# A change to a kernel

A Trainium2 kernel in raw Bass. Each change is traced through the code before it is run; then its result is given, and at the end why.

## The inputs

From the reference program:

~~~python
D_MODEL = 1024
BATCH = 1
SEQ = 512
DEPTH = 1
N_ATTN_HEADS = 8
HEAD_DIM = 64
ATTN_WIDTH = N_ATTN_HEADS * HEAD_DIM
N_CONV_GROUPS = 8
CONV_GROUP_DIM = 64
CONV_WIDTH = N_CONV_GROUPS * CONV_GROUP_DIM
CONV_KSIZE = 3
D_FF = 2816
Q_BLOCK = 128
N_SUBLAYERS = 3
N_MOD = 3
EPS = 1e-6
FFN_RES_WEIGHT = 0.5
MIX_IN_WIDTH = 3 * CONV_WIDTH + 3 * ATTN_WIDTH + 2 * D_MODEL
CHUNK = 64
PLE_DIM = 256
GMLP_GROUPS = 8
GMLP_GROUP_DIM = 128
GMLP_WIDTH = GMLP_GROUPS * GMLP_GROUP_DIM
GMLP_BLOCK = 128
FOX_HEADS = 16
FOX_HEAD_DIM = 64
FOX_WIDTH = FOX_HEADS * FOX_HEAD_DIM
CONV_WIDTH_2 = 3
N_BRANCH = 2
IN_COLS = 2 * GMLP_WIDTH + 3 * FOX_WIDTH + FOX_HEADS + N_BRANCH * D_MODEL
_drawn_inputs = setup_inputs
def setup_inputs(seed=0):
    out = dict(first_inputs(seed))
    for name, value in second_inputs(seed + 1).items():
        if name != "x":
            out[name + "_2"] = value
    return out
def setup_inputs(seed=0):
    import zlib
    import numpy as np
    out = dict(_drawn_inputs(seed))
    spreads = {}
    factors = {'norm1_g': 8.0,
     'norm2_g': 6.278,
     'b_merge': 8.0,
     'norm3_g': 45.82,
     'norm_mix_g_2': 4.313,
     'gmlp_ln_g_2': 8.0,
     'gmlp_ln_b_2': 8.0,
     'norm_ffn_g_2': 12.215,
     'conv_b_2': 12.459,
     'norm_ple_g_2': 200.0,
     'norm_final_g_2': 22.534,
     'gmlp_b_s_2': 3.014,
     'p_2': 8.0,
     'w_ple_2': 8.0,
     'w_ple_gate_2': 8.0}
    for name, (base, spread) in spreads.items():
        noise = np.random.default_rng([zlib.crc32(name.encode()), seed]).standard_normal(out[name].shape)
        drawn = base * np.exp(spread * noise) if base else spread * noise
        out[name] = __import__('jax').numpy.asarray(drawn.astype(out[name].dtype))
    for name, factor in factors.items():
        out[name] = (out[name] * factor).astype(out[name].dtype)
    return out
~~~

## The kernel

This version passes the check below. Parts that the changes do not touch are left out, as marked.

~~~python
from collections import deque
from contextlib import ExitStack
import numpy as np
from concourse import mybir
ACT = mybir.ActivationFunctionType
ALU = mybir.AluOpType
F32 = mybir.dt.float32
F32R = mybir.dt.float32r
BF16 = mybir.dt.bfloat16
P = 128
T = 512
D = 1024
ND = D // P
NFF = 22
HALF = NFF // 2
NB = T // P
EPS = 1e-6
# ... lines 18 to 24 stand in the diff
NVEC = 0
# ... lines 26 to 31 left out
    VEC[_name] = NVEC
# ... lines 33 to 35 left out
BOTH = (0, 1)
class Signal:
    def __init__(self, handle):
        self.handle, self.n, self.at = handle, 0, {}
    def inc(self, *keys, by=1):
        self.n += by
        for key in keys:
            assert self.at.get(key, self.n) == self.n, key
            self.at[key] = self.n
        return self.handle, by
# ... lines 46 to 50 left out
    def wait_ge(self, signal, key):
        if self.counting:
            return
        value = signal.at[key]
        if self.seen.get(id(signal), 0) < value:
            self.seen[id(signal)] = value
            self.engine.wait_ge(signal.handle, value)
# ... lines 58 to 69 left out
    def next(self):
        b = self.ids[self.i % len(self.ids)]
        self.i += 1
        return b
def halves_of(half):
    return BOTH if half is None else (half,)
def columns(half):
    return FULL if half is None else HALVES[half]
def chunks(name, n=ND, col=0):
    return [(k, name, col + P * k) for k in range(n)]
def mod_col(s, n, d):
# ... lines 81 to 91 stand in the diff
def weight_stream(io):
# ... lines 93 to 99 left out
    def some_ada():
        if left:
            ada(left.pop(0))
    def ffn_tiles(tag, w_gu, w_dn, first=0, between=lambda: None):
        for h in range(2):
            for m in range(HALF * h, HALF * (h + 1)):
# ... lines 106 to 112 stand in the diff
                between()
    first = deque(FIRST_COLS)
    for x in FIRST_STREAM:
        if x == "a":
            ada(first.popleft())
        elif x == "pt":
            weight(x, io["pt"])
        elif x[:3] == "ple":
# ... lines 121 to 131 stand in the diff
            some_ada()
# ... lines 133 to 168 left out
    out, due, done, last = [], float(skip), 0, 24 * n_tiles
    def matmul():
        nonlocal done
        if done and done % 24 == 0:
            out.append(("end", done // 24 - 1))
        if done < last:
            out.append(("mm", done))
        done += 1
# ... lines 177 to 231 left out
    out, later, when = [], deque(), {}
# ... lines 233 to 253 left out
    out, later = [], deque()
# ... lines 255 to 279 left out
def block_kernel(nc, io):
    ctx = ExitStack()
    base = (nc.sbuf_base + 63) // 64 * 64
    def sb(name, shape, dt, at):
        return nc.alloc_sbuf_tensor_at(name, shape, dt, offset=base + at)
# ... lines 285 to 292 stand in the diff
    def const(name, shape, dt):
        nonlocal cat
        n = 2 if dt == BF16 else 4
        for s in shape[1:]:
            n *= s
        t = sb(name, shape, dt, cat)
        cat += (n + 31) // 32 * 32
        return t
    vecs = const("vecs_t", [P, NVEC], F32)
# ... lines 302 to 304 left out
    gfold = const("gfold_t", [P, ND], F32)
    ident = const("ident_t", [P, P], F32)
    ident_b = const("ident_b", [P, P], BF16)
    mask_b = const("mask_b", [P, P], BF16)
    mask1_b = const("mask1_b", [P, P], BF16)
    ones = const("ones_t", [P, 1], F32)
# ... lines 311 to 316 stand in the diff
    inv2 = const("inv2_t", [P, NB], F32)
    b_f = const("b_f_t", [16, 1], F32)
# ... lines 319 to 325 left out
    late = cat
    negone = const("negone_t", [P, P], F32)
# ... lines 328 to 334 stand in the diff
    sq = [ar(f"sq{i}", [P, T], F32, 64 + 2 * i) for i in range(2)]
    sq2 = [ar(f"sqb{i}", [P, T], F32, 76 + 2 * i) for i in range(2)]
    ssq = [ar("ssq0", [P, T], F32, 68), ar("ssq1", [P, T], F32, 74)]
    u0 = [ar(f"u0_{i}", [P, T // 2], F32, 70 + i) for i in range(4)]
    ple_s = [ar(f"ple_s{i}", [P, ND // 2, T], F32, 56 + 14 * i) for i in range(2)]
    bs_all = ar("bs_all", [P, ND, P], F32, 56)
    ws_s = ar("ws_s", [P, ND, P], F32, 70)
# ... lines 342 to 349 stand in the diff
    act_lo = ar("act_lo", [P, HALF, T], F32R, 22)
# ... lines 351 to 399 left out
    bank = [ctx.enter_context(nc.psum_tensor(f"bank{i}", [P, T], F32)) for i in range(8)]
    ncs = nc.dram_tensor("ncs_scratch", [16, T], F32, kind="Internal").ap()
    ple_d = nc.dram_tensor("ple_scratch", [P, ND, T], F32, kind="Internal").ap()
    e_d = nc.dram_tensor("e_scratch", [P, ND, P], F32, kind="Internal").ap()
    signals = []
    def signal(name):
        signals.append(Signal(ctx.enter_context(nc.semaphore(name))))
        return signals[-1]
    def f32(ap):
        return ap.bitcast(F32)
    def vec(name, i):
        c = VEC[name] + i
        return vecs[:, c:c + 1]
    stream = weight_stream(io)
    names = [x[1] for x in stream if x[0] == "w"]
    split_index = {name: j for j, name in enumerate(names)}
# ... lines 416 to 428 stand in the diff
    raw_before, split_place, split_before = {}, {}, {}
# ... lines 430 to 453 left out
    def raw_landed(i):
        return s_raw[raw_place(i)]
    s_w_hi, s_w_lo, s_ada = signal("s_w_hi"), signal("s_w_lo"), signal("s_ada")
# ... lines 457 to 463 stand in the diff
    s_out = signal("s_out")
    BANK = {}
    s_const, s_ident, s_mask, s_tri = signal("s_const"), signal("s_ident"), signal("s_mask"), signal("s_tri")
    s_ws_mask, s_e = signal("s_ws_mask"), signal("s_e")
# ... lines 468 to 473 stand in the diff
    s_kl_zero = signal("s_kl_zero")
    s_v_act, s_v_dve = signal("s_v_act"), signal("s_v_dve")
# ... lines 476 to 487 left out
    def x_ready(stage, d):
        return (s_x[d // 2], 0) if stage == "n0" else (s_res, (stage, d, 0))
    def ssq_done(stage, d):
        return s_ssq_dve if stage == "n0" or d == ND - 1 else s_ssq_pool
# ... lines 492 to 500 left out
    ob_x = Operand(ob_hi, ob_lo, lambda k, h: (s_o_hi, ("b", k)), lambda k, h: (s_o_lo, ("b", k)))
# ... lines 502 to 507 stand in the diff
    mix2_scalar, scalar_when = mix2_scalar_order(mix2_events)
    mix2_vector = mix2_vector_order(mix2_events, scalar_when)
    A0, A1, A2, AO = 4, 5, 6, 7
    COL = {0: (A0, 0, 0), 1: (A1, 0, 512), 3: (A1, 384, 896), 2: (A2, 0, 1024)}
# ... lines 512 to 519 left out
        if stage in ("n1", "n3", "n5"):
# ... lines 521 to 524 left out
    first_tiles = {"n1": ("m12", "m16", "m13", "m17"), "n2": ("2g0", "2u0", "2g1", "2u1"),
                   "n3": ("n16", "n24", "n17", "n25"), "n4": ("3g0", "3u0", "3g1", "3u1"),
                   "n5": ("pg0", "pg1", "pg2", "pg3")}
    def conv_step(j):
        return divmod(3 * (j % 4) + 2 - j // 4, 3)
    def tensor_program(e, counting):
        q = Waits(e, counting)
        frees = {b: [] for b in range(8)}
        def open_bank(b):
            for s, key in frees[b]:
                q.wait_ge(s, key)
        def one(b, piece, part, x, half, start, stop, done=()):
# ... lines 537 to 549 left out
        def single(b, key, pieces, x, half=None, tail=0, used=()):
# ... lines 551 to 563 left out
        def some(gen, n):
            for _ in range(n):
                next(gen, None)
# ... lines 567 to 570 left out
            def chunk(k, half=None):
                for b, name in zip(bs, tiles):
                    for part in (0, 2, 1):
                        end = k == ND - 1 and part == 1
                        done = [(name, None), ("used", name)] if end and half != 0 else ()
                        one(b, (k, name, P * k), part, x, half, k == 0 and part == 0 and half != 1, end, done)
                if k == ND - 1 and half != 0:
                    for b, name in zip(bs, tiles):
                        BANK[name, None] = b
                        frees[b] = freed(name)
# ... lines 581 to 586 left out
        def natural(key, tiles, x, ids, freed):
# ... lines 588 to 591 left out
            for j, name in enumerate(tiles):
                for y in range(2):
                    k = 2 * j + y
                    for i, b in enumerate(bs):
                        for part in (0, 2, 1):
# ... lines 597 to 603 left out
                            if part == 1 and y == 1 and (i == NB - 1 or j == len(tiles) - 1):
                                done = [((key, i), None)] if j == len(tiles) - 1 else []
                                m.then_inc(*s_out.inc(*done, *([("used", name)] if i == NB - 1 else [])))
            for i, b in enumerate(bs):
                frees[b] = freed(i)
        def sums(stage, half, fold):
# ... lines 610 to 624 stand in the diff
            b = 6 + half
            q.wait_ge(s_ident, 0)
# ... lines 627 to 631 left out
        def boundary(stage, x, banks, freed, fold=False):
# ... lines 633 to 637 left out
            def second():
                for d, key, pieces, used in last:
                    b = banks.next()
# ... lines 641 to 661 stand in the diff
            for k in range(ND):
                chunk(k, 1)
        def ffn(tag, stage, x, banks, freed, beside=None):
# ... lines 665 to 710 left out
        def qk_freed(ph, base_q):
            def freed(name):
                j = int(name[1:])
# ... lines 714 to 755 stand in the diff
# ... lines 756 to 772 left out
        used = [BANK[n, None] for n in first_tiles["n1"]]
# ... lines 774 to 829 left out
        banks = Banks(range(4))
# ... lines 831 to 842 left out
        banks = Banks(range(8))
# ... lines 844 to 846 left out
        banks = Banks(range(6))
# ... lines 848 to 857 left out
        used = [BANK[n, None] for n in first_tiles["n3"]]
# ... lines 859 to 869 left out
        frees[b] = [(s_f, 0)]
# ... lines 871 to 914 left out
        banks = Banks(range(4))
# ... lines 916 to 945 left out
        banks = Banks(range(6))
# ... lines 947 to 972 left out
    def scalar_program(e, counting):
        q = Waits(e, counting)
        sq_prev = [[[[], []], [[], []]] for _ in range(2)]
        ssq_prev = [[], []]
        done = {"split": 0}
        def psum(key, half=None):
# ... lines 979 to 983 left out
        def split_hi():
            j = done["split"]
            name = names[j]
            i = stream_index[name]
            q.wait_ge(raw_landed(i), i)
            if split_before[name]:
                q.wait_ge(s_out, ("used", split_before[name]))
            e.activation(hi_of(name), raw_of(i), ACT.Copy).then_inc(*s_w_hi.inc(name))
            done["split"] = j + 1
# ... lines 993 to 995 left out
        def stat(stage, d, half=None, fold=False, pumped=None):
            c = columns(half)
            if pumped and d == ND - 2:
# ... lines 999 to 1005 stand in the diff
                    for s, key in ssq_prev[x]:
                        q.wait_ge(s, key)
                    e.activation(ssq[x][:, c], hres[:, d, c], ACT.Square, **kw).then_inc(*s_sq.inc(*keys))
                    continue
# ... lines 1010 to 1024 stand in the diff
        def u_high(stage, d, h, shift):
            q.wait_ge(s_u0, (stage, d, h))
            q.wait_ge(s_out, (u_used[stage], None))
            x, dst = u0[d % 4][:, :], u_hi[:, d, HALVES[h]]
            if shift is None:
                e.activation(dst, x, ACT.Copy).then_inc(*s_u_hi.inc((stage, d, h)))
            else:
                c = mod_col(shift, 0, d)
                q.wait_ge(s_ada, c)
                e.activation(dst, x, ACT.Identity, bias=mod[:, c:c + 1]).then_inc(*s_u_hi.inc((stage, d, h)))
        def boundary(stage, shift, fold=False):
            table(SQRT)
            last = last_tiles(stage)
# ... lines 1038 to 1051 stand in the diff
                if d == 3:
# ... lines 1053 to 1074 left out
        def ffn(tag, stage, glue, fold=False):
            for h in range(2):
                for m in range(HALF * h, HALF * (h + 1)):
                    glue(tag, m)
                    act_high(tag, m)
                    pump(f"{tag}u{max(m, first_pairs[tag] - 1)}")
                for d in range(ND - h):
                    name = f"{tag}d{h}{d}b"
                    if h:
                        stat(stage, d, fold=fold, pumped=name)
                    if h == 0 or d < ND - 2:
                        pump(name)
        def queries(ph, c, key, scale, ps=BOTH):
# ... lines 1088 to 1094 left out
        def keys(ph, c, key, ps=BOTH):
# ... lines 1096 to 1124 left out
        def last_dense(stage):
# ... lines 1126 to 1128 left out
            pump(f"{x}2")
# ... lines 1130 to 1147 stand in the diff
        def first_high(d):
            x, c, g = u0_full[d % 4][:, :], mod_col(0, 0, d), mod_col(0, 1, d)
            q.wait_ge(s_vecs, 0)
            q.wait_ge(s_ada, g)
            e.activation(gmul[:, d:d + 1], mod[:, g:g + 1], ACT.Identity, scale=vec("norm1_g", d),
                         bias=vec("norm1_g", d)).then_inc(*s_gain_act.inc(d))
            q.wait_ge(s_gain_act, d)
            q.wait_ge(s_u0, ("n0", d))
            q.wait_ge(s_ada, c)
# ... lines 1157 to 1182 stand in the diff
        boundary("n1", 1)
# ... lines 1184 to 1354 left out
        later = []
        def gate(d, half=None):
# ... lines 1357 to 1388 left out
    def vector_program(e, counting):
        q = Waits(e, counting)
        done = {"stream": 0}
        def psum(key, half=None):
# ... lines 1393 to 1405 left out
        def pump(name):
# ... lines 1407 to 1423 stand in the diff
                q.wait_ge(s_rt, (stage, half, "2"))
                e.reciprocal(inv2[:, c], rt2[:, c]).then_inc(*s_inv.inc((stage, half, "2")))
# ... lines 1426 to 1446 left out
        def boundary(stage, shift, gain, col, early, fold=False):
            last = last_tiles(stage)
            def u_up_to(k, h, n):
                for i in range(n, min(k + 1, ND) + 1):
                    if i < ND:
                        u_scaled(stage, i, h, gain)
                    if i:
                        u_low(stage, i - 1, h, shift)
# ... lines 1455 to 1470 stand in the diff
                n = u_up_to(k, 1, n)
# ... lines 1472 to 1484 left out
        def gain_of(s, d):
            c = mod_col(s, 1, d)
            q.wait_ge(s_ada, c)
            e.scalar_tensor_tensor(gmul[:, ND * s + d:ND * s + d + 1], mod[:, c:c + 1], 1.0, vec(f"norm{s + 1}_g", d),
                                   ALU.add, ALU.mult).then_inc(*s_gain.inc((s, d)))
        def gains(s):
# ... lines 1491 to 1497 stand in the diff
                q.wait_ge(s_ada, c + d)
            e.tensor_scalar(gres[:, ND * x:ND * (x + 1)], mod[:, c:c + ND], 0.5, None,
                            op0=ALU.mult).then_inc(*s_gain.inc(("half", x)))
            q.wait_ge(s_gain, ("half", x))
        def half_gate(x):
            return lambda d: gres[:, ND * x + d:ND * x + d + 1]
# ... lines 1504 to 1526 left out
        def act_low(tag, m):
            h, i = divmod(m, HALF)
            q.wait_ge(s_glu, (tag, m))
# ... lines 1530 to 1536 stand in the diff
                    act_low(tag, m)
# ... lines 1538 to 1542 left out
                for d in range(ND - h):
                    key = f"{tag}d{h}{d}"
                    if h == 0:
# ... lines 1546 to 1552 left out
                        i.then_inc(*s_res.inc((stage + "+", d)))
                    else:
# ... lines 1555 to 1563 stand in the diff
            for p in ps:
# ... lines 1565 to 1618 left out
        e.memset(ones[:, :], 1.0).then_inc(*s_const.inc("ones"))
# ... lines 1620 to 1625 stand in the diff
                q.wait_ge(s_u_lo, ("n0", d - 4))
            e.tensor_tensor(u0_full[d % 4][:, :], hres[:, d, :], bank[6][:, :], ALU.mult).then_inc(*s_u0.inc(("n0", d)))
        def first_low(d):
            q.wait_ge(s_u_hi, ("n0", d))
            e.tensor_tensor(u_lo[:, d, :], u0_full[d % 4][:, :], f32(u_hi[:, d, :]),
                            ALU.subtract).then_inc(*s_u_lo.inc(("n0", d)))
        def prepare_up_to(name):
# ... lines 1633 to 1667 stand in the diff
            e.memset(ws_s[64:128, :, 0:64], 0.0).then_inc(*s_ws_mask.inc(0))
        def constants():
            q.wait_ge(s_lnb_in, 0)
            q.wait_ge(s_bs_in, 0)
            for x in range(2):
                q.wait_ge(s_out, ("const", x))
                for i in range(4):
                    g = 4 * x + i
                    m = e.scalar_tensor_tensor(e_s[:, g, :], bank[6 + x][:, P * i:P * (i + 1)], lnb[:, g:g + 1],
# ... lines 1677 to 1685 stand in the diff
        pump("m17")
# ... lines 1687 to 1763 left out
        for d in range(ND):
# ... lines 1765 to 1776 stand in the diff
            for d in range(ND):
                c = HALVES[h]
                e.scalar_tensor_tensor(hres[:, d, c], hres[:, d, c], vec("final_g", d), bank[6 + h][:, 0:256], ALU.mult,
                                       ALU.mult).then_inc(*s_final.inc((d, h)))
# ... lines 1781 to 1891 left out
        later = []
        def gate(d, half=None):
# ... lines 1894 to 1937 left out
    def pool_program(e, counting):
        q = Waits(e, counting)
        def add_square(stage, d, half=None, fold=False):
# ... lines 1941 to 1973 left out
# ... lines 1974 to 1983 stand in the diff
                        channel_multiplier=1).then_inc(*s_tri.inc("tri"))
        q.wait_ge(s_tri, "tri")
        q.wait_ge(s_const, "negone")
# ... lines 1987 to 2043 left out
    def sync_program(e, counting):
        q = Waits(e, counting)
        done = {"load": 0}
        def load():
            i = done["load"]
            done["load"] = i + 1
            if raw_before[i] is not None:
                kind, name, _, _ = stream[raw_before[i]]
                if kind == "a":
# ... lines 2053 to 2074 stand in the diff
            e.dma_start(lnb[:, :], io["ln_b"].rearrange("o (g c) -> c (o g)", c=P)).then_inc(*s_lnb_in.inc(0, by=16))
# ... lines 2076 to 2082 stand in the diff
        def store(half, d):
# ... lines 2084 to 2087 left out
        for half in BOTH:
# ... lines 2089 to 2130 left out
    vecs = np.concatenate([cols(i[name]) for name in VEC], axis=1)
# ... lines 2132 to 2137 left out
        "w_gu_1": tiles(i["ffn1_w_gu"][0]),
# ... lines 2139 to 2165 left out
    io = {k: nc.dram_tensor(f"in_{k}_dram", s, F32, kind="ExternalInput").ap() for k, s in shapes.items()}
# ... lines 2167 to 2176 left out
~~~

## The check

Each version is built for the chip and then run in the instruction-level simulator with its race detector on. The run must end, and the outputs must be finite and agree with the reference within bounds. A version can fail by a data race, a semaphore race, a deadlock, NaN or inf, wrong values, a read of memory that it has not written, or a refusal by the build. The simulator fills memory that was never written with NaN and refuses most reads of bytes that still belong to an earlier tile. The race detector takes semaphore waits and drains, with what follows from them, as order. Queue order serves between TensorE's matmuls and transposes, except in the row-tile case below; on another engine it does not order a compute instruction's write after an earlier compute instruction's read, whatever the distance. It also counts as data races, when nothing orders them, two engines on one PSUM bank and 32-partition quadrant, reads included; two matmuls from different row tiles of one tiling mode into one bank and quadrant; and two Pool instructions in which different Q7 cores both read or both write the same 16 partitions, the cores being counted from each operand's start partition. A wait on an engine's compute instruction covers its earlier compute instructions. Most reads of SBUF or PSUM bytes last written under another tensor's name are refused, padding included.

## Change 1, to the kernel above

~~~diff
--- before.py
+++ after.py
@@ -18,7 +18,7 @@
 KB = 1024
 SQRT, LOG_EXP, SILU = 3, 6, 18
 N_RAW = 4
-N_MORE = 8
+N_MORE = 9
 N_SPLIT = 6
 N_EARLY = 3
 VEC = {}
@@ -81,11 +81,10 @@
     return (3 * s + n) * ND + d
 FIRST_COLS = [mod_col(0, n, d) for d in range(ND) for n in (0, 1)]
 FIRST_OUTS = ("g0", "u0", "g1", "u1", "g2", "u2")
-FIRST_STREAM = ("pt", "ple0", "a", "a", "1g0", "1u0", "a", "a", "ple1", "a", "a", "1g1", "1u1", "a", "a", "1g2", "1u2",
-                "a", "a", "a", "a", "a", "a", "a", "a")
-FIRST_STEPS = ((0, 0), ("warm", 6), (0, 1), ("embed", 4), ("embed", 5), (0, 2), (1, 0), ("embed", 6),
-               (0, 3), (1, 1), (2, 0), ("embed", 7), (0, 4), (1, 2), (1, 3), (2, 1), (0, 5), (1, 4), (1, 5), (2, 2), (2, 3),
-               (0, 6), (1, 6), (2, 4), (2, 5), (0, 7), (1, 7), (2, 6), (2, 7))
+FIRST_STREAM = (("pt", "ple0", "a", "a", "ple1", "1g0", "1u0", "a", "a", "1g1", "1u1", "a", "a", "1g2", "1u2")
+                + 10 * ("a",) + ("1g3", "1u3"))
+FIRST_STEPS = ((0, 0), ("embed", 7), ("warm", 8), (0, 1), (1, 0), (1, 1), ("warm", 6), (2, 0), (2, 1),
+               *[(g, k) for k in range(2, 8) for g in range(3)])
 EARLY = {"pt": 0, "ple0": 1, "ple1": 2, "1g3": 0, "1u3": 1}
 MIX1 = (8, 4, 0, 14, 18, 9, 5, 1, 15, 19, 10, 6, 2, 11, 7, 3, 24, 25, 26, 27, 28, 29)
 MIX2 = (4, 18, 26, 19, 27, 5, 20, 28, 21, 29, 22, 30, 0, 23, 31, 1, 2, 3, 6, 7)
@@ -106,7 +105,7 @@
                 if m >= first:
                     weight(f"{tag}g{m}", io[w_gu][m])
                     weight(f"{tag}u{m}", io[w_gu][NFF + m])
-                between()
+                    between()
             for d in range(ND):
                 weight(f"{tag}d{h}{d}a", io[w_dn][d, h, :, 0:768], 768)
                 weight(f"{tag}d{h}{d}b", io[w_dn][d, h, :, 768:1408], 640)
@@ -121,11 +120,12 @@
             weight(x, io["w_ple"][int(x[3])])
         else:
             weight(x, io["w_gu_1"][(NFF if x[1] == "u" else 0) + int(x[2])])
-    ffn_tiles("1", "w_gu_1", "w_dn_1", first=3, between=some_ada)
+    ffn_tiles("1", "w_gu_1", "w_dn_1", first=4, between=some_ada)
     for j in (12, 16, 13, 17):
         weight(f"m{j}", io["w_mix"][j])
     for k in range(4):
         weight(f"mv{k}", io["w_mix_v"][k])
+        some_ada()
     for j in MIX1 + (30, 31):
         weight(f"m{j}", io["w_mix"][j])
         if not 12 <= j < 20:
@@ -285,8 +285,10 @@
     at = 0
     hres = sb("hres", [P, ND, T], F32, at); at += 16 * KB
     u_hi = sb("u_hi", [P, ND, T], F32R, at); at += 16 * KB
-    u_lo = sb("u_lo", [P, ND, T], F32R, at); at += 16 * KB
+    u_lo = sb("u_lo", [P, ND, T], F32R, at)
+    first_sq = sb("first_sq", [P, ND, T], F32, at); at += 16 * KB
     w_raw = [sb(f"w_raw{i}", [P, 1024], F32, at + 4 * KB * i) for i in range(N_RAW)]; at += 4 * KB * N_RAW
+    w_hi_at = at
     w_hi = [sb(f"w_hi{i}", [P, 1024], F32R, at + 4 * KB * i) for i in range(N_SPLIT)]; at += 4 * KB * N_SPLIT
     w_lo = [sb(f"w_lo{i}", [P, 1024], F32R, at + 4 * KB * i) for i in range(N_SPLIT)]; at += 4 * KB * N_SPLIT
     cat = at
@@ -311,6 +313,7 @@
     lnb = const("lnb_t", [P, ND], F32)
     eps = const("eps_t", [P, 1], F32)
     eps2 = const("eps2_t", [P, 1], F32)
+    sum_w = const("sum_w", [P, 4], F32)
     rt = const("rt_t", [P, NB], F32)
     inv = const("inv_t", [P, NB], F32)
     rt2 = const("rt2_t", [P, NB], F32)
@@ -328,7 +331,7 @@
     negtri_r = const("negtri_r", [P, P], F32R)
     negone_r = const("negone_r", [P, P], F32R)
     cact = const("cact_t", [P, D], F32)
-    arena = (cat + 63) // 64 * 64
+    arena = cat + (w_hi_at - cat) % 256
     assert base + arena + 86 * KB + 32 <= nc.sbuf_usable_end, base + arena + 86 * KB - nc.sbuf_usable_end
     def ar(name, shape, dt, kb):
         return sb(name, shape, dt, arena + int(kb * KB))
@@ -342,8 +345,10 @@
     e_s = ar("e_s", [P, ND, P], F32, 74)
     u0_full = [ar(f"u0f_{i}", [P, T], F32, 78 + 2 * i) for i in range(4)]
     negtri = ar("negtri_s", [P, P], F32, 68)
-    raw_more = [ar(f"raw_m{i}", [P, 1024], F32, 4 * i if i < 7 else 52) for i in range(N_MORE)]
-    raw_ffn = [ar(f"raw_f{i}", [P, 1024], F32, kb) for i, kb in enumerate((78, 82, 64, 60))]
+    raw_more = [ar(f"raw_m{i}", [P, 1024], F32, 4 * i if i < 7 else (52, 64)[i - 7]) for i in range(N_MORE)]
+    raw_ffn = [ar(f"raw_f{i}", [P, 1024], F32, kb) for i, kb in enumerate((60, 78, 82))]
+    c_row = ar("c_row", [1, D], F32, 70)
+    one_row = ar("one_row", [1, P], F32, 74)
     x_hi = [ar(f"x_hi{i}", [P, 1024], F32R, 28 + 8 * i) for i in range(N_EARLY)]
     x_lo = [ar(f"x_lo{i}", [P, 1024], F32R, 32 + 8 * i) for i in range(N_EARLY)]
     act_hi = ar("act_hi", [P, HALF, T], F32R, 0)
@@ -416,13 +421,14 @@
     stream_index = {x[1]: i for i, x in enumerate(stream)}
     size = {x[1]: x[3] for x in stream}
     raws = raw_more + w_raw + raw_ffn
+    wide = (9, 10, 11, 12, 8, 13, 14, 15)
     first_end = 2 * (N_MORE + N_RAW)
-    wide_end = first_end + (stream_index["1u21"] + 1 - first_end) // (2 * N_RAW) * 2 * N_RAW
+    wide_end = first_end + (stream_index["1u21"] + 1 - first_end) // len(wide) * len(wide)
     def raw_place(i):
         if i < first_end:
             return i % (N_MORE + N_RAW)
         if i < wide_end:
-            return N_MORE + (i - first_end) % (2 * N_RAW)
+            return wide[(i - first_end) % len(wide)]
         return N_MORE + (i - wide_end) % N_RAW
     def raw_of(i):
         return raws[raw_place(i)][:, 0:stream[i][3]]
@@ -457,7 +463,8 @@
     s_vecs, s_c = signal("s_vecs"), signal("s_c")
     s_x = [signal(f"s_x{i}") for i in range(4)]
     s_ws_in, s_lnb_in, s_bs_in, s_bf_in = signal("s_ws_in"), signal("s_lnb_in"), signal("s_bs_in"), signal("s_bf_in")
-    s_ple_out, s_ple_in, s_e_out, s_e_in = signal("s_ple_out"), signal("s_ple_in"), signal("s_e_out"), signal("s_e_in")
+    s_ple_in, s_e_out, s_e_in = signal("s_ple_in"), signal("s_e_out"), signal("s_e_in")
+    s_ple_out = [signal(f"s_ple_out{i}") for i in range(2)]
     s_ws2_in, s_ncs_out = signal("s_ws2_in"), signal("s_ncs_out")
     s_cum = [signal(f"s_cum{i}") for i in range(4)]
     s_result = signal("s_result")
@@ -468,6 +475,7 @@
     s_res, s_sq, s_ssq_pool, s_ssq_dve = signal("s_res"), signal("s_sq"), signal("s_ssq_pool"), signal("s_ssq_dve")
     s_rt, s_inv, s_u0, s_u_hi, s_u_lo = signal("s_rt"), signal("s_inv"), signal("s_u0"), signal("s_u_hi"), signal("s_u_lo")
     s_gain, s_gain_act, s_cact, s_embed = signal("s_gain"), signal("s_gain_act"), signal("s_cact"), signal("s_embed")
+    s_crow = signal("s_crow")
     s_silu, s_glu, s_conv, s_a_hi, s_a_lo = signal("s_silu"), signal("s_glu"), signal("s_conv"), signal("s_a_hi"), signal("s_a_lo")
     s_conv0 = signal("s_conv0")
     s_q_hi, s_q, s_k_hi, s_kl, s_k = signal("s_q_hi"), signal("s_q"), signal("s_k_hi"), signal("s_kl"), signal("s_k")
@@ -502,6 +510,8 @@
     ga_x = Operand(ga_hi, ga_lo, lambda k, h: (s_g_hi, k), lambda k, h: (s_g_lo, k))
     ma_x = Operand(ma_hi, ma_lo, lambda k, h: (s_m_hi, ("a", k)), lambda k, h: (s_m_lo, ("a", k)))
     mb_x = Operand(mb_hi, mb_lo, lambda k, h: (s_m_hi, ("b", k)), lambda k, h: (s_m_lo, ("b", k)))
+    direct = ("n1", "n3", "n5")
+    behind = {"n1": (18, 8), "n2": (30, 10), "n3": (20, 10), "n4": (30, 10), "n5": (18, 8)}
     u_used = {"n1": "1u21", "n2": "m39", "n3": "2u21", "n4": "ng15", "n5": "3u21"}
     first_pairs = {"1": 3, "2": 2, "3": 2}
     mix1_events, mix2_events, gating_events = mix1_order(), mix2_order(), gating_order()
@@ -610,15 +620,24 @@
             out = bank[6 + half]
             open_bank(6 + half)
             q.wait_ge(s_const, "eps")
-            group = [(ssq[0], ones, 0)]
+            last = sq[(ND - 1) % 2]
             if fold:
-                group += [(ssq[1], ones, 2), (ssq[0], eps, 2)]
-            for x in range(2 if fold else 1):
-                q.wait_ge(ssq_done(stage, ND - 1), (stage, x, ND - 1, half))
+                q.wait_ge(s_const, "sum_w")
+                group = [(ssq[0], sum_w[:, 0:2], 0), (ssq[1], ones[:, :], 1), (last, sum_w[:, 2:4], 0)]
+            elif stage in direct:
+                group = [(ssq[0], ones[:, :], 0), (last, ones[:, :], 0)]
+            else:
+                group = [(ssq[0], ones[:, :], 0)]
+            if stage in direct:
+                for x in range(2 if fold else 1):
+                    q.wait_ge(s_ssq_pool, (stage, x, ND - 2, half))
+                q.wait_ge(s_sq, (stage, 0, ND - 1, half))
+            else:
+                q.wait_ge(s_ssq_dve, (stage, 0, ND - 1, half))
             for i in range(2):
-                c = 256 * half + P * i
+                c, o = 256 * half + P * i, 256 + (2 if fold else 1) * i
                 for j, (t, w, col) in enumerate(group):
-                    m = e.matmul(out[:, 256 + col + i:257 + col + i], t[:, c:c + P], w[:, :],
+                    m = e.matmul(out[:, o + col:o + col + w.shape[1]], t[:, c:c + P], w,
                                  start=i == 0 and j == 0, stop=True, skip_group_check=True)
             m.then_inc(*s_out.inc(("sum", stage, half)))
         def spread(key, half, col, start):
@@ -641,21 +660,20 @@
                     yield from single(b, key, pieces, x, 1, used=used)
                     frees[b] = [(s_res, (stage, d, 1))]
             gen = second()
-            some(gen, sum(3 * len(p) for _, _, p, _ in last) - 21)
+            some(gen, sum(3 * len(p) for _, _, p, _ in last) - behind[stage][0])
             sums(stage, 0, fold)
-            some(gen, 8)
+            some(gen, behind[stage][1])
             q.wait_ge(s_inv, (stage, 0))
             spread(("inv", stage, 0), 0, inv2 if fold else inv, False)
             drain(gen)
             chunk = outer(first_tiles[stage], normed(stage), banks, freed)
-            chunk(0, 0)
-            chunk(1, 0)
+            for k in range(4):
+                chunk(k, 0)
             sums(stage, 1, fold)
-            chunk(2, 0)
-            chunk(3, 0)
+            chunk(4, 0)
             q.wait_ge(s_inv, (stage, 1))
             spread(("inv", stage, 1), 1, inv2 if fold else inv, False)
-            for k in range(4, ND):
+            for k in range(5, ND):
                 chunk(k, 0)
             for h in BOTH:
                 frees[6 + h] = [(s_u0, (stage, ND - 1, h))]
@@ -714,42 +732,52 @@
                 return [(s_q if j < base_q + 4 * (1 + (ph == "b")) else s_kl, (ph, j % (4 if ph == "a" else 8), 1))]
             return freed
         banks = Banks(range(6))
-        def warm(n):
-            open_bank(7)
+        def warm(n, b):
+            open_bank(b)
             q.wait_ge(s_ident, 0)
             for _ in range(n):
-                e.matmul(bank[7][:, 0:P], ident[:, :], ident[:, :], start=True, stop=True, skip_group_check=True)
+                e.matmul(bank[b][:, 0:P], ident[:, :], ident[:, :], start=True, stop=True, skip_group_check=True)
         def embed(d):
-            b = banks.next() if d < 4 else 7
+            b = banks.next() if d < 7 else 7
             name = f"ple{d // 4}"
             drain(single(b, ("emb", d), chunks(name, 2, 256 * (d % 4)), pt_x,
                          used={3: ("ple0",), 7: ("ple1", "pt")}.get(d, ())))
             frees[b] = [(s_embed, d)]
-        warm(14)
-        for d in range(4):
-            embed(d)
-        warm(4)
-        q.wait_ge(s_const, "eps")
-        q.wait_ge(s_ssq_dve, ("n0", 0, ND - 1, 0))
-        for i in range(NB):
-            m = e.matmul(bank[7][:, i:i + 1], ssq[0][:, P * i:P * (i + 1)], ones[:, :], start=i == 0, stop=True,
+        warm(16, 5)
+        q.wait_ge(s_const, "row")
+        q.wait_ge(s_crow, 0)
+        for x in range(2):
+            m = e.matmul(bank[6 + x][:, :], one_row[:, :], c_row[:, T * x:T * (x + 1)], start=True, stop=True,
                          skip_group_check=True)
+            frees[6 + x] = [(s_cact, x)]
+        m.then_inc(*s_out.inc(("c", None)))
+        warm(12, 5)
+        embed(0)
+        embed(1)
+        open_bank(7)
+        for k in range(0, ND, 2):
+            q.wait_ge(s_ssq_dve, ("n0", k))
+            for i in range(NB):
+                m = e.matmul(bank[7][:, i:i + 1], first_sq[:, k, P * i:P * (i + 1)], ones[:, :], start=k == 0 and i == 0,
+                             stop=True, skip_group_check=True)
         m.then_inc(*s_out.inc(("sum", "n0", 1)))
         frees[7] = [(s_rt, ("n0", 0))]
-        q.wait_ge(s_ident, 0)
+        embed(2)
+        open_bank(6)
         q.wait_ge(s_inv, ("n0", 0))
         for i in range(NB):
             m = e.matmul(bank[6][:, P * i:P * (i + 1)], inv[:, i:i + 1].to_broadcast([P, P]), ident[:, :],
                          start=i == 0, stop=True, skip_group_check=True)
         m.then_inc(*s_out.inc(("inv", "n0", 0)))
         frees[6] = [(s_u0, ("n0", ND - 1))]
-        warm(10)
+        for d in (3, 4, 5, 6):
+            embed(d)
         def first_group(g):
             return outer(["1" + x for x in FIRST_OUTS[2 * g:2 * g + 2]], first_u, banks, glu_freed("1"))
         groups = []
         for g, i in FIRST_STEPS:
             if g == "warm":
-                warm(i)
+                warm(i, 7)
             elif g == "embed":
                 embed(i)
             else:
@@ -999,7 +1027,7 @@
                 pump(pumped)
             for h in halves_of(half):
                 q.wait_ge(*x_ready(stage, d) if stage == "n0" else (s_res, (stage, d, h)))
-            for x in range(2 if fold else 1):
+            for x in range(2 if fold and d < ND - 1 else 1):
                 kw = {"scale": vec("final_g", d)} if x else {}
                 keys = [(stage, x, d, h) for h in halves_of(half)]
                 if d == 0:
@@ -1010,15 +1038,18 @@
                 for h in halves_of(half):
                     for s, key in sq_prev[x][d % 2][h]:
                         q.wait_ge(s, key)
-                    sq_prev[x][d % 2][h] = [(ssq_done(stage, d), (stage, x, d, h))]
+                    if d == ND - 1 and stage in direct:
+                        sq_prev[x][d % 2][h] = [(s_out, ("sum", stage, h))]
+                    else:
+                        sq_prev[x][d % 2][h] = [(ssq_done(stage, d), (stage, x, d, h))]
                 e.activation((sq, sq2)[x][d % 2][:, c], hres[:, d, c], ACT.Square, **kw).then_inc(*s_sq.inc(*keys))
         def inverse(stage, half, fold=False):
             b, c = 6 + half, slice(2 * half, 2 * half + 2)
             q.wait_ge(s_out, ("sum", stage, half))
             if fold:
-                e.activation(rt2[:, c], bank[b][:, 258:260], ACT.Sqrt, scale=1.0 / D,
+                e.activation(rt2[:, c], bank[b][:, 257:260:2], ACT.Sqrt, scale=1.0 / D,
                              bias=eps2[:, :]).then_inc(*s_rt.inc((stage, half, "2")))
-            e.activation(rt[:, c], bank[b][:, 256:258], ACT.Sqrt, scale=1.0 / D,
+            e.activation(rt[:, c], bank[b][:, 256:260:2] if fold else bank[b][:, 256:258], ACT.Sqrt, scale=1.0 / D,
                          bias=eps[:, :]).then_inc(*s_rt.inc((stage, half)))
             for x in range(2 if fold else 1):
                 ssq_prev[x] = [(s_out, ("sum", stage, half))]
@@ -1038,14 +1069,13 @@
             for d, *_ in last:
                 stat(stage, d, 0, fold)
             inverse(stage, 0, fold)
-            u_high(stage, 0, 0, shift)
-            u_high(stage, 1, 0, shift)
+            for d in range(5):
+                u_high(stage, d, 0, shift)
             for d, *_ in last:
                 stat(stage, d, 1, fold)
-            u_high(stage, 2, 0, shift)
-            u_high(stage, 3, 0, shift)
+            u_high(stage, 5, 0, shift)
             inverse(stage, 1, fold)
-            for d in range(4, ND):
+            for d in range(6, ND):
                 u_high(stage, d, 0, shift)
             for d in range(ND):
                 u_high(stage, d, 1, shift)
@@ -1130,18 +1160,25 @@
             for d in range(3, 6):
                 stat(stage, d)
                 pump(f"{x}{d}")
+        e.dma_start(c_row[:, :], io["c"]).then_inc(*s_c.inc(0, by=16))
         e.dma_start(vecs[:, :], io["vecs"]).then_inc(*s_vecs.inc(0, by=16))
         table(SILU)
+        q.wait_ge(s_c, 0)
+        e.activation(c_row[:, :], c_row[:, :], ACT.Silu).then_inc(*s_crow.inc(0))
+        def first_square(d):
+            q.wait_ge(*x_ready("n0", d))
+            e.activation(first_sq[:, d, :], hres[:, d, :], ACT.Square).then_inc(*s_sq.inc(("n0", d)))
         split_hi()
         split_hi()
-        q.wait_ge(s_c, 0)
-        e.activation(cact[:, :], cact[:, :], ACT.Silu).then_inc(*s_cact.inc(0))
+        first_square(0)
+        first_square(1)
         table(SQRT)
-        for d in range(ND):
-            stat("n0", d)
+        for d in range(2, ND):
+            first_square(d)
+        split_hi()
+        q.wait_ge(s_const, "eps")
         q.wait_ge(s_out, ("sum", "n0", 1))
         e.activation(rt[:, :], bank[7][:, 0:NB], ACT.Sqrt, scale=1.0 / D, bias=eps[:, :]).then_inc(*s_rt.inc(("n0", 0)))
-        ssq_prev[0] = [(s_out, ("sum", "n0", 1))]
         def embed(d):
             q.wait_ge(s_out, (("emb", d), None))
             e.activation(ple_s[d // 4][:, d % 4, :], psum(("emb", d))[:, :], ACT.Copy).then_inc(*s_embed.inc(d))
@@ -1157,26 +1194,30 @@
             e.activation(x, x, ACT.Identity, scale=gmul[:, d:d + 1], bias=mod[:, c:c + 1]).then_inc(*s_u_hi.inc(("n0+", d)))
             q.wait_ge(s_u_hi, ("n0+", d))
             e.activation(u_hi[:, d, :], x, ACT.Copy).then_inc(*s_u_hi.inc(("n0", d)))
-        for d in range(4):
-            embed(d)
+        split_hi()
+        embed(0)
         split_hi()
         first_high(0)
+        embed(1)
+        embed(2)
+        embed(3)
         split_hi()
         split_hi()
         first_high(1)
-        split_hi()
         embed(4)
-        first_high(2)
-        split_hi()
         embed(5)
         split_hi()
-        first_high(3)
         split_hi()
         embed(6)
+        first_high(2)
+        first_high(3)
+        embed(7)
         first_high(4)
-        embed(7)
-        for d in range(5, ND):
-            first_high(d)
+        first_high(5)
+        split_hi()
+        first_high(6)
+        split_hi()
+        first_high(7)
         q.wait_ge(s_tri, 1)
         ffn("1", "n1", swiglu)
         q.wait_ge(s_e_out, 0)
@@ -1407,17 +1448,15 @@
             while done["stream"] < stream_end(name):
                 prepare()
         def add_square(stage, d, half=None, fold=False):
-            if d == 0 or (stage != "n0" and d < ND - 1):
+            if d == 0 or (stage != "n0" and d < ND - 1) or stage in direct:
                 return
             c = columns(half)
-            for x in range(2 if fold else 1):
-                keys = [(stage, x, d, h) for h in halves_of(half)]
-                for h in halves_of(half):
-                    q.wait_ge(s_sq, (stage, x, d, h))
-                    if d > 1:
-                        q.wait_ge(ssq_done(stage, d - 1), (stage, x, d - 1, h))
-                e.tensor_tensor(ssq[x][:, c], ssq[x][:, c], (sq, sq2)[x][d % 2][:, c],
-                                ALU.add).then_inc(*s_ssq_dve.inc(*keys))
+            for h in halves_of(half):
+                q.wait_ge(s_sq, (stage, 0, d, h))
+                if d > 1:
+                    q.wait_ge(ssq_done(stage, d - 1), (stage, 0, d - 1, h))
+            e.tensor_tensor(ssq[0][:, c], ssq[0][:, c], sq[d % 2][:, c],
+                            ALU.add).then_inc(*s_ssq_dve.inc(*[(stage, 0, d, h) for h in halves_of(half)]))
         def invert(stage, half, fold=False):
             c = slice(2 * half, 2 * half + 2)
             if fold:
@@ -1455,16 +1494,17 @@
                 return max(n, min(k + 1, ND) + 1)
             for d, key, _, _ in last:
                 residual(stage, d, key, 0, col, early)
-                add_square(stage, d, 0, fold)
+                add_square(stage, d, 0)
             invert(stage, 0, fold)
-            n = u_up_to(0, 0, 0)
+            n = u_up_to(3, 0, 0)
             for d, key, _, _ in last:
                 residual(stage, d, key, 1, col, early)
-                add_square(stage, d, 1, fold)
-            n = u_up_to(2, 0, n)
+            n = u_up_to(4, 0, n)
+            for d, *_ in last:
+                add_square(stage, d, 1)
+            n = u_up_to(5, 0, n)
             invert(stage, 1, fold)
-            n = u_up_to(4, 0, n)
-            for k in range(4, ND):
+            for k in range(6, ND):
                 n = u_up_to(k, 0, n)
             n = 0
             for k in range(ND):
@@ -1491,7 +1531,15 @@
             for d in range(ND):
                 gain_of(s, d)
             q.wait_ge(s_gain, (s, ND - 1))
+        def gain(s):
             return lambda d: gmul[:, ND * s + d:ND * s + d + 1]
+        def small():
+            gains(1)
+            e.tensor_tensor(gfold[:, :], vecs[:, VEC["final_g"]:VEC["final_g"] + ND],
+                            vecs[:, VEC["norm_mix_g_2"]:VEC["norm_mix_g_2"] + ND], ALU.mult).then_inc(*s_gain.inc("fold"))
+            g = vec("final_g", ND - 1)
+            e.scalar_tensor_tensor(sum_w[:, 3:4], g, g, eps[:, :], ALU.mult, ALU.add).then_inc(*s_const.inc("sum_w"))
+            q.wait_ge(s_gain, "fold")
         def gate_half(s, x):
             c = mod_col(s, 2, 0)
             for d in range(ND):
@@ -1530,7 +1578,7 @@
             q.wait_ge(s_a_hi, (tag, h, i))
             e.tensor_tensor(act_lo[:, i, :], ff_a[m % 3][:, :], f32(act_hi[:, i, :]),
                             ALU.subtract).then_inc(*s_a_lo.inc((tag, h, i)))
-        def ffn(tag, stage, glue, before, col, half=None, fold=False, beside=None):
+        def ffn(tag, stage, glue, before, col, half=None, beside=None, later=None):
             for h in range(2):
                 for m in range(HALF * h, HALF * (h + 1)):
                     glue(tag, m)
@@ -1555,9 +1603,11 @@
                         residual(stage, d, key, None, col, lambda d, _: (s_res, (stage + "+", d)))
                         if d == ND - 2:
                             pump(key + "b")
-                        add_square(stage, d, fold=fold)
+                        add_square(stage, d)
                     if h == 0 or d < ND - 2:
                         pump(key + "b")
+                    if h and d == 2 and later:
+                        later()
         def queries(ph, c, key, scale, ps=BOTH):
             s = c % 2
             q.wait_ge(s_q_hi, (ph, c, 1))
@@ -1620,6 +1670,9 @@
         e.memset(negone[:, :], -1.0).then_inc(*s_const.inc("negone"))
         e.memset(eps2[:, :], EPS * EPS).then_inc(*s_const.inc("eps2"))
         e.memset(eps[:, :], EPS).then_inc(*s_const.inc("eps"))
+        e.memset(one_row[:, :], 1.0).then_inc(*s_const.inc("row"))
+        for i, x in enumerate((1.0, EPS, 1.0)):
+            e.memset(sum_w[:, i:i + 1], x).then_inc(*s_const.inc(("sum_w", i)))
         def first_normed(d):
             q.wait_ge(s_out, ("inv", "n0", 0))
             if d >= 4:
@@ -1633,35 +1686,34 @@
             while done["stream"] <= stream_index[name]:
                 prepare()
         prepare_up_to("ple0")
-        for d in range(ND):
-            add_square("n0", d)
-        q.wait_ge(s_cact, 0)
+        for x in range(2):
+            q.wait_ge(s_out, ("c", None))
+            e.tensor_copy(cact[:, T * x:T * (x + 1)], bank[6 + x][:, :]).then_inc(*s_cact.inc(x))
+        for d in range(0, ND, 2):
+            a, b = first_sq[:, d, :], first_sq[:, d + 1, :]
+            q.wait_ge(s_sq, ("n0", d + 1))
+            e.tensor_tensor(a, a, b, ALU.add).then_inc(*s_ssq_dve.inc(("n0", d)))
+        q.wait_ge(s_cact, 1)
         q.wait_ge(s_vecs, 0)
-        prepare_up_to(mod_col(0, 0, 0))
+        prepare_up_to(mod_col(0, 1, 0))
         q.wait_ge(s_rt, ("n0", 0))
         e.reciprocal(inv[:, :], rt[:, :]).then_inc(*s_inv.inc(("n0", 0)))
-        prepare_up_to(mod_col(0, 1, 0))
+        prepare_up_to("ple1")
         first_normed(0)
-        prepare_up_to("1g0")
+        prepare_up_to(mod_col(0, 0, 1))
         first_low(0)
         prepare_up_to(mod_col(0, 1, 1))
         first_normed(1)
-        prepare_up_to("ple1")
+        prepare_up_to("1u1")
         first_low(1)
         prepare_up_to(mod_col(0, 1, 2))
         first_normed(2)
-        prepare_up_to("1g1")
+        prepare_up_to(mod_col(0, 0, 3))
         first_low(2)
         prepare_up_to(mod_col(0, 1, 3))
-        first_normed(3)
-        prepare_up_to("1g2")
-        first_low(3)
-        first_normed(4)
-        for d in range(4, ND):
-            prepare_up_to(mod_col(0, 1, d))
-            if d < ND - 1:
-                first_normed(d + 1)
-                prepare_up_to(mod_col(0, 0, d + 1))
+        for d in range(3, ND):
+            first_normed(d)
+            prepare_up_to(mod_col(0, 1, d + 1) if d < ND - 1 else "1u3")
             first_low(d)
         def constant_mask():
             q.wait_ge(s_ws_in, 0)
@@ -1677,9 +1729,9 @@
                                                bs_all[:, g, :], ALU.mult, ALU.add)
                 m.then_inc(*s_e.inc(x))
         ffn("1", "n1", swiglu, lambda d, h: x_ready("n0", d), half_gate(0), half=(0, 0),
-            beside={5: constant_mask, 8: constants})
+            beside={5: constant_mask, 8: constants}, later=small)
         q.wait_ge(s_e_out, 0)
-        boundary("n1", 1, gains(1), half_gate(0), lambda d, h: (s_res, ("n1+", d)))
+        boundary("n1", 1, gain(1), half_gate(0), lambda d, h: (s_res, ("n1+", d)))
         for c in range(2):
             queries("a", c, f"m{12 + c}", 0.125)
             keys("a", c, f"m{16 + c}")
@@ -1765,12 +1817,10 @@
             q.wait_ge(s_ada, mod_col(1, 2, d))
         def mix_gate(d):
             return mod[:, mod_col(1, 2, d):mod_col(1, 2, d) + 1]
+        gains(2)
         last_dense("n2", mix_gate, lambda d, h: (s_res, ("n1", d, h or 0)))
-        boundary("n2", 2, gains(2), mix_gate, lambda d, h: (s_res, ("n1", d, h)))
-        ffn("2", "n3", swiglu, lambda d, h: (s_res, ("n2", d, h)), half_gate(1), half=(2, 1), fold=True)
-        e.tensor_tensor(gfold[:, :], vecs[:, VEC["final_g"]:VEC["final_g"] + ND],
-                        vecs[:, VEC["norm_mix_g_2"]:VEC["norm_mix_g_2"] + ND], ALU.mult).then_inc(*s_gain.inc("fold"))
-        q.wait_ge(s_gain, "fold")
+        boundary("n2", 2, gain(2), mix_gate, lambda d, h: (s_res, ("n1", d, h)))
+        ffn("2", "n3", swiglu, lambda d, h: (s_res, ("n2", d, h)), half_gate(1), half=(2, 1))
         boundary("n3", None, lambda d: gfold[:, d:d + 1], half_gate(1), lambda d, h: (s_res, ("n3+", d)), fold=True)
         def final(h):
             q.wait_ge(s_out, ("inv3", h))
@@ -1974,10 +2024,10 @@
         q.wait_ge(s_mask, "zero1")
         e.affine_select(mask1_b[:, :], mask1_b[:, :], [[1, P]], ALU.is_gt, -1e30, base=0,
                         channel_multiplier=-1).then_inc(*s_mask.inc(1))
-        q.wait_ge(s_embed, ND - 1)
-        q.wait_ge(s_u_lo, ("n0", ND - 1))
+        q.wait_ge(s_ada, FIRST_COLS[9])
         for i in range(2):
-            e.dma_start(ple_d[:, 4 * i:4 * i + 4, :], ple_s[i][:, :, :]).then_inc(*s_ple_out.inc(i, by=16))
+            q.wait_ge(s_embed, 4 * i + 3)
+            e.dma_start(ple_d[:, 4 * i:4 * i + 4, :], ple_s[i][:, :, :]).then_inc(*s_ple_out[i].inc(0, by=16))
         e.memset(negtri[:, :], -1.0).then_inc(*s_tri.inc("ones"))
         q.wait_ge(s_tri, "ones")
         e.affine_select(negtri[:, :], negtri[:, :], [[-1, P]], ALU.is_ge, 0.0, base=0,
@@ -2053,22 +2103,21 @@
                     q.wait_ge(s_ada, name)
                 else:
                     q.wait_ge(s_w_lo, name)
-            elif i >= first_end:
+            elif raw_place(i) >= N_MORE + N_RAW:
+                q.wait_ge(s_ple_out[0], 0)
                 q.wait_ge(s_u_lo, ("n0", ND - 1))
-                q.wait_ge(s_ple_out, 1)
             e.dma_start(raw_of(i), stream[i][2]).then_inc(*raw_landed(i).inc(i, by=16))
         def load_beyond(name):
             while done["load"] < min(stream_end(name) + N_RAW, len(stream)):
                 load()
         load()
         load()
-        e.dma_start(cact[:, :], io["c"].to_broadcast([P, D])).then_inc(*s_c.inc(0, by=16))
         for i in range(4):
             e.dma_start(hres[:, 2 * i:2 * i + 2, :], io["xt"][:, 2 * i:2 * i + 2, :]).then_inc(*s_x[i].inc(0, by=16))
         while done["load"] <= stream_index["1u6"]:
             load()
         for i in range(2):
-            q.wait_ge(s_ple_out, i)
+            q.wait_ge(s_ple_out[i], 0)
         e.dma_start(ws_s[:, :, :], io["ws"]).then_inc(*s_ws_in.inc(0, by=16))
         e.dma_start(bs_all[:, :, :].rearrange("p g c -> p (g c)"), io["b_s"].to_broadcast([P, D])).then_inc(*s_bs_in.inc(0, by=16))
         with nc.allow_non_contiguous_dma("one word of the norm's bias for each partition and group"):
@@ -2076,7 +2125,7 @@
         e.dma_start(b_f[:, :], io["b_f"]).then_inc(*s_bf_in.inc(0, by=16))
         load_beyond(names[-1])
         for i in range(2):
-            q.wait_ge(s_ple_out, i)
+            q.wait_ge(s_ple_out[i], 0)
         q.wait_ge(s_a_hi, ("3", 1, HALF - 1))
         q.wait_ge(s_a_lo, ("3", 1, HALF - 1))
         e.dma_start(ple[:, :, :], ple_d).then_inc(*s_ple_in.inc(0, by=16))
~~~

### Trace

1. Hunks in order.
 - N_MORE 8 to 9.
 - New FIRST_STREAM and FIRST_STEPS.
 - `between()` moves inside `if m >= first`; `first=4`; `some_ada()` follows each mv tile.
 - `first_sq` aliases u_lo.
 - `sum_w` is added and the arena alignment changes.
 - raw_more gets 64 KB, raw_ffn becomes 60/78/82, and c_row (70) and one_row (74) are added.
 - `wide` maps raw places.
 - s_ple_out splits in two; s_crow is new.
 - `direct` and `behind` appear; `sums` uses sq[1] directly.
 - The boundary chunks are reordered.
 - The prologue of TensorE, ScalarE and VectorE is reordered; c is spread by matmul into banks 6 and 7.
 - rt reads stride 2.
 - The gains split into `gains`/`gain`/`small`.
 - Pool and SP waits change.

2. Stream. FIRST_STREAM has 15+10+2 = 27 entries with 2+2+2+10 = 16 "a", equal to len(FIRST_COLS). Indices: pt 0, ple0 1, a 2–3, ple1 4, 1g0 5, 1u0 6, a 7–8, 1g1 9, 1u1 10, a 11–12, 1g2 13, 1u2 14, a 15–24, 1g3 25, 1u3 26. Later some_ada calls: the trailing `between()` at the `for d` level remains, so old 22+16 = 38, new 18+16+4 = 38.

3. Are columns late? `gate_half(0, 0)` needs 8; only 7 precede 1d00a (m = 4..10), and the eighth follows 1d00b. The call site and `stream_end` are left out. `small` runs after `pump("1d12b")`, by which 7+8+11 = 26 have passed, against 24 for stages 0 and 1 if the left-out order goes by stage. `gains(2)` comes after 38 plus the 20 calls of the MIX1 loop, enough for all 56. No printed line shows a shortage.

4. Raw places. Places 0–8 are raw_more, 9–12 w_raw, 13–15 raw_ffn. first_end = 26; index 26 takes place 9 (before it, index 22), 27 place 10, 28 place 11, 29 place 12, 30 place 8 (before it, 21), 31–33 places 13–15, 34 place 9 again. Place 13 covers 60–64 KB, inside ple_s[0] (56–64): the load waits `s_ple_out[0]`. Places 14 and 15 cover u0f: `q.wait_ge(s_u_lo, ("n0", ND - 1))`. These stand in the `elif` of the first use, where raw_before is None.

5. Does place 8 (64–68) meet sq? The n0 stage no longer writes sq. In n1, `stat` writes it after s_res, which VectorE raises after its low split of every wide tile; that split waits for ScalarE's high one, so ScalarE's own read is covered as well.

6. c_row and one_row lie in ple_s[1] (70–78). Who reads last? TensorE's two c matmuls. embed(4), the first write of ple_s[1], waits for ("emb", 4), a later TensorE instruction. Before the read: s_c, then `s_crow`, and `("row")`. K=1 fp32, 512 columns, one bank each: legal.
 VectorE copies banks 6 and 7 into cact after ("c", None), raising s_cact 0 and 1; `open_bank(7)` and `open_bank(6)` wait on them before the sum and the inv spread. Warm matmuls sit on bank 5, which nothing reads before embed(5).

7. first_sq. ScalarE writes it, and VectorE adds the odd into the even after s_sq d+1. TensorE adds four pairs, with `start` only at k=0, i=0. Columns 1–3 then have clear bits and overwrite, as the Trainium skill's PSUM page describes; k=2..6 accumulate. first_low(0) overwrites u_lo after inv, which follows rt and the sum, so both TensorE's and VectorE's reads are ordered.

8. Can the prologue lock?
 - ScalarE: pt, ple0, squares, ple1, rt, 1g0, embed 0, 1u0, high 0, embeds 1–3, 1g1, 1u1, high 1, embeds 4–5, 1g2, 1u2, embed 6, highs 2–3, embed 7, highs 4–5, 1g3, high 6, 1u3, high 7.
 - TensorE: c, embeds 0–1, sum, embed 2, inv, embeds 3–6, (0,0), embed 7.
 - embed(6) takes bank 0 and waits for s_embed 0, raised before high 0. ple1's low split precedes first_normed(0), so embeds 4–6 start.
 - (0,0) needs first_low(0) and 1u0's low; neither needs embed 7. ScalarE's embed 7 needs highs 2–3, which need first_normed(2) and (3), only columns up to (0,1,3) and the 1u2 low.
 - 1g3 reuses pt's place after embed 7, already passed. Index 26's load waits for column (0,1,6), prepared at d=5. first_low(7) follows "1u3", whose high half is issued before high 7.
 No cycle forms. Groups get banks 1–2, 3–4 and 5,0 after seven `next` calls.

9. Pool. The ple stores wait for s_embed 3 and 7, each with its own semaphore. Negtri at 68 lies under ssq[0]; ScalarE waits `s_tri, 1` before ffn, so the n1 square into ssq[0] follows it. The removed u_lo wait guarded nothing in ple_s or negtri, and the raw loads carry their own.

10. `sums`, fold. Columns 256+2i get Σx²; columns 257+2i get EPS·ssq0 + ssq1 + (g7²+EPS)·sq, the old quantity. The first matmul writes both columns at i=0, and the ones matmul then accumulates on column 257. i=1 finds clear bits. The stride-2 slices 256:260:2 and 257:260:2 give 256,258 and 257,259. `small` writes sum_w column 3 after the wait ending `gains`, which covers the eps memset; TensorE waits for "sum_w".

11. Direct waits. Pool's d=6 covers ssq; s_sq d=7 covers sq[1]. The next writer of sq[1] waits for `(s_out, ("sum", stage, h))`. sq2 at d=7 is skipped, so its last reader stays Pool at d=5. In n2 and n4, VectorE still adds d=7 and `sums` waits on s_ssq_dve.

12. Boundary order. VectorE: u_up_to(3) makes scaled 0–4 and low 0–3; ScalarE's highs 0–4 need scaled 0–4. Then residual half 1, scaled 5 and low 4, add_square, scaled 6 and low 5 (ScalarE's high 5 comes after its half-1 stat, whose s_res is up), invert 1. TensorE's chunks 0–3 need low 3, `sums(1)` needs the half-1 stat, chunk 4 needs low 4, all before invert 1. The u0 ring of four: scaled 4 follows low 0. Then k=6 and 7 finish low 7. No lock.

13. Space grows by 32 bytes of sum_w and at most about 250 of alignment; the total cannot be formed from the printed lines.

14. Riskiest is first_sq over u_lo, closed by `q.wait_ge(s_inv, ("n0", 0))` behind the sum and `first_normed` behind the spread. What remains open is the left-out column timing of step 3 and the space total. The forecast is a pass.

Verdict before the run: it passes the check (chance of passing: 77 in 100).

### Result

The version passed the check. It also gave the right result on a Trainium2 chip.

## Why change 1 passed

A near version failed with a semaphore race:

~~~text
SemaphoreRace: SP (I-291) waits for semaphore $129 s_ple_out >= 16, which can be met by Pool (I-19004) (incremented it to 16) and also by Pool (I-19005) (incremented it to 32): on hardware the wait may pass after either.
~~~

From that version to this one:

~~~diff
--- before.py
+++ after.py
@@ -464,5 +464,6 @@
     s_x = [signal(f"s_x{i}") for i in range(4)]
     s_ws_in, s_lnb_in, s_bs_in, s_bf_in = signal("s_ws_in"), signal("s_lnb_in"), signal("s_bs_in"), signal("s_bf_in")
-    s_ple_out, s_ple_in, s_e_out, s_e_in = signal("s_ple_out"), signal("s_ple_in"), signal("s_e_out"), signal("s_e_in")
+    s_ple_in, s_e_out, s_e_in = signal("s_ple_in"), signal("s_e_out"), signal("s_e_in")
+    s_ple_out = [signal(f"s_ple_out{i}") for i in range(2)]
     s_ws2_in, s_ncs_out = signal("s_ws2_in"), signal("s_ncs_out")
     s_cum = [signal(f"s_cum{i}") for i in range(4)]
@@ -2025,7 +2026,7 @@
                         channel_multiplier=-1).then_inc(*s_mask.inc(1))
         q.wait_ge(s_ada, FIRST_COLS[9])
-        q.wait_ge(s_embed, ND - 1)
         for i in range(2):
-            e.dma_start(ple_d[:, 4 * i:4 * i + 4, :], ple_s[i][:, :, :]).then_inc(*s_ple_out.inc(i, by=16))
+            q.wait_ge(s_embed, 4 * i + 3)
+            e.dma_start(ple_d[:, 4 * i:4 * i + 4, :], ple_s[i][:, :, :]).then_inc(*s_ple_out[i].inc(0, by=16))
         e.memset(negtri[:, :], -1.0).then_inc(*s_tri.inc("ones"))
         q.wait_ge(s_tri, "ones")
@@ -2104,5 +2105,5 @@
                     q.wait_ge(s_w_lo, name)
             elif raw_place(i) >= N_MORE + N_RAW:
-                q.wait_ge(s_ple_out, 0)
+                q.wait_ge(s_ple_out[0], 0)
                 q.wait_ge(s_u_lo, ("n0", ND - 1))
             e.dma_start(raw_of(i), stream[i][2]).then_inc(*raw_landed(i).inc(i, by=16))
@@ -2117,5 +2118,5 @@
             load()
         for i in range(2):
-            q.wait_ge(s_ple_out, i)
+            q.wait_ge(s_ple_out[i], 0)
         e.dma_start(ws_s[:, :, :], io["ws"]).then_inc(*s_ws_in.inc(0, by=16))
         e.dma_start(bs_all[:, :, :].rearrange("p g c -> p (g c)"), io["b_s"].to_broadcast([P, D])).then_inc(*s_bs_in.inc(0, by=16))
@@ -2125,5 +2126,5 @@
         load_beyond(names[-1])
         for i in range(2):
-            q.wait_ge(s_ple_out, i)
+            q.wait_ge(s_ple_out[i], 0)
         q.wait_ge(s_a_hi, ("3", 1, HALF - 1))
         q.wait_ge(s_a_lo, ("3", 1, HALF - 1))
~~~

The easiest place to break is SP's early load into `raw_ffn`. Place 13 (60–64 KB) lies in `ple_s[0]`, so that load needs only the first of Pool's two `ple_d` stores. `s_ple_out[0]` has one increment of 16, so `q.wait_ge(s_ple_out[0], 0)` can be met by that store alone.

The near version waited with key 0 on a shared `s_ple_out`: value 16, while two Pool stores raised the count to 16 and 32. The message names this: I-291's wait can be met by I-19004 or I-19005. The deciding rule is the message's; the Trainium skill's page on DMA queues gives the chip's reason: increments from two transfers in flight mix, so 16 need not mean the first has landed. The raw load could then overwrite `ple_s[0]` while it is still being stored.

The kernel before the change shared the semaphore too, but its first wait was `q.wait_ge(s_ple_out, 1)`, value 32, which only both stores together reach; `seen` then dropped the later wait for 16. The new version also issues each store after its own `q.wait_ge(s_embed, 4 * i + 3)`.

The trace in hindsight. The forecast was right. Steps 4 and 9 touch the deciding point: the load waits `s_ple_out[0]`, and the stores have "each with its own semaphore". Neither asks whether a wait for 16 on one shared semaphore could be met by either store, and step 14 names `first_sq` as riskiest instead.

Step 3 is false in "7+8+11 = 26 have passed": the calls after `1d10b` and `1d11b` also precede `1d12b`, giving 28, so its margin over 24 was understated. Step 6's "Warm matmuls sit on bank 5" holds only for the two calls before `embed(0)`: those of `FIRST_STEPS` run as `warm(i, 7)`, and the first waits for `s_embed` 7 through `open_bank(7)`, a wait that step 8 does not list; ScalarE's embed 7 needs no later TensorE instruction, so no lock follows.

The pass settles the doubts of steps 3 and 13 on column timing and space, both of which rested on left-out lines.

To carry over. When a change moves a wait from the last to an earlier of several DMA increments on one semaphore, check that no other DMA in flight can supply that count; here one semaphore per store settles it.
